# A change to a kernel

A Trainium2 kernel in Tile. Each change is traced through the code before it is run; then its result is given, and at the end why.

## The inputs

From the reference program:

~~~python
D_MODEL = 1024
BATCH = 1
SEQ = 256
DEPTH = 2
N_MIXERS = 2
N_A_LAYERS = (DEPTH + N_MIXERS - 1) // N_MIXERS
N_B_LAYERS = DEPTH // N_MIXERS
D_FF = 4 * D_MODEL
RMS_EPS = 1e-6
ROPE_THETA = 10000.0
N_MOD = 6
D_RNN = 1280
LRU_BLOCKS = 5
LRU_BLOCK = D_RNN // LRU_BLOCKS
CONV_WIDTH = 4
LRU_C = 8.0
N_HEADS = 16
HEAD_DIM = D_MODEL // N_HEADS
KV_DIM = HEAD_DIM
IDX_HEADS = 8
IDX_DIM = 64
TOPK_MAX = 256
Q_BLOCK = 128
B_WIDTHS = (N_HEADS * HEAD_DIM, KV_DIM, KV_DIM, IDX_HEADS * IDX_DIM, IDX_DIM, IDX_HEADS)
B_IN = sum(B_WIDTHS)
B_SPLITS = tuple(int(v) for v in np.cumsum(B_WIDTHS)[:-1])
GRID_W = 64
NA_HEADS = 8
NA_HEAD_DIM = 64
NA_WIN_ROWS = 8
NA_WIN_COLS = 16
NA_WIDTH = NA_HEADS * NA_HEAD_DIM
MLA_HEADS = 8
MLA_Q_RANK = 384
MLA_KV_RANK = 256
MLA_NOPE_DIM = 64
MLA_ROPE_DIM = 32
MLA_V_DIM = 64
MLA_WIDTH = MLA_HEADS * MLA_V_DIM
ROPE_BASE = 10000.0
N_EXPERTS = 16
EC_CAPACITY = 2
EXPERT_FF = 1024
PLE_DIM = 256
IN_COLS = sum(IN_SPLITS)
def setup_inputs(seed=0):
    out = dict(first_inputs(seed))
    for name, value in second_inputs(seed + 1).items():
        if name != "x":
            out[name + "_2"] = value
    return out
def setup_inputs(seed=0):
    import zlib
    import numpy as np
    out = dict(_drawn_inputs(seed))
    spreads = {}
    factors = {'norm_mix_g': 2.783,
     'norm_ffn_g': 2.921,
     'a_conv_b': 3.345,
     'a_gate_r_b': 8.0,
     'a_gate_i_b': 7.833,
     'b_q_norm_g': 8.0,
     'b_k_norm_g': 8.0,
     'norm_mix_2': 7.951,
     'na_rpb_2': 8.0,
     'mla_q_norm_2': 8.0,
     'mla_kv_norm_2': 8.0,
     'norm_moe_2': 7.766,
     'norm_ple_2': 8.0,
     'norm_final_2': 5.653}
    for name, (base, spread) in spreads.items():
        noise = np.random.default_rng([zlib.crc32(name.encode()), seed]).standard_normal(out[name].shape)
        drawn = base * np.exp(spread * noise) if base else spread * noise
        out[name] = __import__('jax').numpy.asarray(drawn.astype(out[name].dtype))
    for name, factor in factors.items():
        out[name] = (out[name] * factor).astype(out[name].dtype)
    return out
~~~

## The kernel

This version passes the check below. Parts that the changes do not touch are left out, as marked.

~~~python
from contextlib import ExitStack
import numpy as np
import concourse.bass as bass
import concourse.tile as tile
from concourse import mybir
from concourse._compat import with_exitstack
F32 = mybir.dt.float32
F32R = mybir.dt.float32r
AF = mybir.ActivationFunctionType
ALU = mybir.AluOpType
AX = mybir.AxisListType
PSUM = bass.MemoryType.PSUM
D = 1024
T = 256
NT = 2
# ... lines 16 to 35 left out
for _n, _w in (("ident", 128), ("iota", 32), ("mla_c", 64), ("mla_s", 64),
# ... lines 37 to 41 left out
def _constants():
# ... lines 43 to 46 left out
    put("ident", np.eye(128, dtype=np.float32))
# ... lines 48 to 124 left out
class Stream:
    def __init__(self, nc, slots, plan):
        self.nc, self.plan, self.free, self.own = nc, plan, list(slots), list(slots)
        self.at = 0
        self.where = {}
        self.want = 0
        self.held = []
        self.back = []
        self.pump()
    def pump(self):
        while self.free and self.at < len(self.plan):
            key, parts = self.plan[self.at]
            slot = self.free.pop(0)
            for view, src in parts:
                DMAK[self.nc.sync.dma_start(out=view(slot), in_=src).ins.name] = key
# ... lines 140 to 144 left out
        slot = self.where.pop(key)
        if any(slot is b for b in self.back):
            self.back = [b for b in self.back if b is not slot]
        elif self.want and any(slot is b for b in self.own):
# ... lines 149 to 157 left out
        out, self.held = self.held[:n], self.held[n:]
# ... lines 159 to 162 left out
    def give(self, slots):
        self.free += slots
        self.pump()
def V3(k, n, off=0):
    return lambda s: s[:, off:off + k * n].rearrange("p (k n) -> p k n", n=n)
def rows(src, k0, k):
    return src[k0 * 128:(k0 + k) * 128, :].rearrange("(k p) n -> p k n", p=128)
@with_exitstack
def body(ctx: ExitStack, tc, A, out, dbg=None):
    nc = tc.nc
    ve, sc, gp, pe = nc.vector, nc.scalar, nc.gpsimd, nc.tensor
    ctx.enter_context(tc.manual_schedule())
    fix = ctx.enter_context(tc.tile_pool(name="fix", bufs=1))
# ... lines 176 to 178 left out
    bankA = [psp.tile([128, 512], F32, name=f"psA{i}") for i in range(4)]
    bankW = [psp.tile([128, 512], F32, name=f"psW{i}") for i in range(4)]
    xt = fix.tile([128, NK, T], F32, name="xt")
    class Parts:
        def __init__(self, halves, part):
            self.halves, self.part = halves, part
        def __getitem__(self, at):
# ... lines 186 to 189 left out
            return self.halves[first // 4][p, slice(o, o + n) if isinstance(c, slice) else o, t]
    def tiles(name, dt, which=None):
        n, shape = {"act": (2, [128, NK, T + 2]), "act2": (2, [128, 8, T]), "spl": (LOOK + 1, [128, 2, SLOT // 2])}[name]
        ts = [fix.tile(shape, dt, name=f"{name}{i}") for i in (which or range(n))]
        if dt == F32:
            return [t.rearrange("p k n -> p (k n)")[:, 0:SLOT] for t in ts]
        return [Parts(ts, i) for i in range(2)] if name == "act2" else ts
    act, act2 = tiles("act", F32R), tiles("act2", F32R)
    misc = fix.tile([128, 5136], F32, name="misc")
# ... lines 199 to 211 left out
    spl = tiles("spl", F32R)
# ... lines 213 to 216 left out
        def matmul(self, *a, **k):
            r = _mm(*a, **k)
            counted["n"] = r.ins.name
            return r
        def transpose(self, *a, **k):
            r = _tr(*a, **k)
            counted["n"] = r.ins.name
            return r
    pe = PEC()
    MARKS.clear()
    def mark(nm):
        MARKS.append((nm, counted["n"]))
# ... lines 229 to 233 left out
    def psA():
        b = bankA.pop(0)
        bankA.append(b)
        return b
# ... lines 238 to 250 left out
    ident = C("ident")
# ... lines 252 to 254 left out
    def load_cols(key, src, c0, n):
        load(key, (V3(NK, n), src[:, c0:c0 + n].rearrange("(k p) n -> p k n", p=128)))
    def load_rows(key, src, k0, k):
        load(key, (V3(k, src.shape[1]), rows(src, k0, k)))
# ... lines 259 to 267 left out
    def load_k512(key, src, c0):
        for i in range(2):
            load(key + (i,), (V3(4, 512), src[512 * i:512 * i + 512, c0:c0 + 512].rearrange("(k p) n -> p k n", p=128)))
    def load_ffn(l, side=lambda j: None):
        for j in range(16):
            load_cols(("f1", l, j), A["ffn_w1"][l], 256 * j, 256)
# ... lines 274 to 286 left out
    def load_in(n, half):
        load_cols(("ain", n, half), A["a_w_in"][n], 256 * half, 256)
# ... lines 289 to 306 left out
    def ada_beside(j):
        for g, n0, n1 in ADA_AT:
            for k in range(NK):
                if j == (ada_step(n0, n1, 4 * k) if k < NBESIDE else n1) // 2 - 1:
                    load_ada_k(1, g, k)
    def ada_step(n0, n1, j):
        return n0 + j * (n1 - n0) // (4 * NBESIDE)
    load_ffn(0, ada_beside)
    for k in range(4):
        load_ada_k(1, 2, k)
    load_k512(("bin", 1), A["b_w_in"], 200)
    load_ada_k(1, 2, 4)
    load_cols(("bin", 0), A["b_w_in"], 0, 200)
    for i in range(2):
        load_k512(("bin", 2 + i), A["b_w_in"], 200 + 512 * (1 + i))
        load_ada_k(1, 2, 5 + i)
    load_ada_k(1, 2, 7)
    for i in range(4):
        load_rows(("bout", i), A["b_w_out"], 2 * i, 2)
    load_ffn(1)
    for l in range(2):
        w = A["w_in_2"][l]
        for k in range(2):
            load_cols(("naqk", l, k, 0), w, 512 * k, 256)
        load_k512(("nav", l), w, 1024)
        for k in range(2):
            load_cols(("naqk", l, k, 1), w, 512 * k + 256, 256)
        for i, n in enumerate((256, 256, 160)):
            load_cols(("lat", l, i), w, 1536 + 256 * i, n)
# ... lines 336 to 344 stand in the diff
        for i in range(4):
            load_rows(("wout", l, i), A["w_out_2"][l], 2 * i, 2)
        for e in range(16):
            if e == 12:
                load_rows(("plew", l), A["ple_w_2"][l], 0, 2)
            for nm in ("1", "3", "2"):
                for i in range(4):
                    load_rows(("moe" + nm, l, e, i), A[f"moe_w{nm}_2"][l, e], 2 * i, 2)
        for i in range(4):
            load_rows(("pleg", l, i), A["ple_gate_w_2"][l], 2 * i, 2)
    sc.dma_start(out=col, in_=A["cols"])
    sc.dma_start(out=con, in_=A["consts"][:, 0:NKEPT])
    gp.dma_start(out=xt, in_=A["xT"])
    st = Stream(nc, ring, plan)
    pieces = []
    def piece(key, view, last):
        pieces.append((key, view, last))
    def piece_cols(key, f, n, last, w=128):
        piece(key, lambda s: V3(NK, n)(s)[:, :, f * 128:f * 128 + w], last)
    def piece_row(key, i, last):
        piece(key, lambda s: s[:, i * 1024:i * 1024 + 1024].rearrange("p (k n) -> p k n", k=1), last)
    def pieces_cols(key):
        for f in range(2):
            piece_cols(key, f, 256, f == 1)
    def pieces_rows(key):
        for i in range(2):
            piece_row(key, i, i == 1)
    def pieces_k512(key):
        for i in range(2):
# ... lines 374 to 385 left out
    for what, n, *half in lru:
        if what == "in":
            pieces_cols(("ain", n, half[0]))
        elif what == "ri":
            pieces_gates(n)
        elif what == "out":
            pieces_rows(("aout", n))
    pieces_ffn(0)
    pieces_k512(("bin", 1))
    for i in range(4):
        piece(("bin", 0), lambda s, i=i: V3(NK, 200)(s)[:, 2 * i:2 * i + 2, :], i == 3)
    for i in range(2):
        pieces_k512(("bin", 2 + i))
    for i in range(4):
        pieces_rows(("bout", i))
    pieces_ffn(1)
    for l in range(2):
        def pieces_qk(j):
            for k in range(2):
                piece_cols(("naqk", l, k, j // 2), j % 2, 256, j % 2 == 1)
        pieces_qk(0)
        pieces_k512(("nav", l))
        for j in range(1, 4):
            pieces_qk(j)
        for i in range(2):
            pieces_cols(("lat", l, i))
        piece_cols(("lat", l, 2), 0, 160, False)
        piece_cols(("lat", l, 2), 1, 160, True, 32)
        for i, nf in enumerate((2, 1)):
            for f in range(nf):
# ... lines 416 to 424 stand in the diff
        for i in range(4):
            pieces_rows(("wout", l, i))
        barriers.add(len(pieces))
        for i in range(4):
            pieces_rows(("pleg", l, i))
    ready, buf_of, pinned = {}, {}, []
    low_by = {"eng": ve}
    pos = {"split": 0, "use": 0}
    def split_next():
        i = pos["split"]
        key, view, last = pieces[i]
        src = view(st.get(key))
        k, n = src.shape[1], src.shape[2]
        buf = spl.pop(0)
        spl.append(buf)
        h, lw = (buf[:, i, 0:k * n].rearrange("p (k n) -> p k n", n=n) for i in range(2))
        sc.activation(out=h, in_=src, func=AF.Copy)
        low_by["eng"].tensor_tensor(out=lw, in0=src, in1=h.bitcast(F32), op=ALU.subtract)
        if last:
            st.done(key)
        ready[i] = (h, lw)
        buf_of[i] = buf
        pos["split"] += 1
    def use_piece(key, lag=0, pin=False):
        i = pos["use"]
        assert pieces[i][0] == key, (pieces[i][0], key)
        while pos["split"] <= i:
            split_next()
        while pos["split"] < len(pieces) and pos["split"] < i + len(spl) - lag and pieces[pos["split"]][0] in st.where:
# ... lines 454 to 465 left out
    def look_ahead(n=LOOK + 1):
        i = pos["use"]
        while pos["split"] < len(pieces) and pos["split"] < i + n and pieces[pos["split"]][0] in st.where:
            split_next()
    def mm3(ps, s_hi, s_lo, m_hi, m_lo, first, last):
        pe.matmul(ps, s_hi, m_hi, start=first, stop=False)
        pe.matmul(ps, s_lo, m_hi, start=False, stop=False)
        pe.matmul(ps, s_hi, m_lo, start=False, stop=last)
    def ws(ps, key, rhs, c0=0, pc=None):
# ... lines 475 to 479 left out
    def wm(banks, key, lhs, k0, ktot, kl=None, pc=None):
# ... lines 481 to 483 left out
        for i in range(kk):
            k = k0 + i
            for tt in range(NT):
                xh = lhs[0][:, kl + i, tt * 128:tt * 128 + 128]
                xl = lhs[1][:, kl + i, tt * 128:tt * 128 + 128]
                for n, b in enumerate(banks[tt]):
# ... lines 490 to 492 left out
    def ws_multi(outs, keys, rhs, behind):
        pcs = [use_piece(k, i) for i, k in enumerate(keys)]
# ... lines 495 to 529 left out
    def last_rows(banks, keys, ms, stages, beside=None):
        pcs = [use_piece(k, i) for i, k in enumerate(keys)]
        def mm(p):
            for c in (2 * p, 2 * p + 1):
                for i, pc in enumerate(pcs):
# ... lines 535 to 551 left out
        sc.activation(out=t, in_=flatc(pair(xt, p)), func=AF.Square)
# ... lines 553 to 575 left out
    def stat():
        nst["ps"] = ps = psA() if nst.get("in_a") else psW()
        for tt in range(NT):
# ... lines 579 to 581 left out
        ve.tensor_scalar(out=v, in0=nst["ps"][:, 0:2], scalar1=1.0 / D, scalar2=EPS, op0=ALU.mult, op1=ALU.add)
        gp.tensor_tensor(out=rr, in0=v, in1=mhalf[:, 0:2], op=ALU.pow)
    def row_of_r():
        ps = nst["ps"]
        for tt in range(NT):
            pe.matmul(ps[:, 128 + 128 * tt:256 + 128 * tt], rr[:, tt:tt + 1].broadcast_to([128, 128]), ident,
                      start=True, stop=True)
        sc.activation(out=rb, in_=ps[:, 128:384], func=AF.Copy)
    def hi_of(dst, a):
        def f(p):
            for c in (2 * p, 2 * p + 1):
                sc.activation(out=dst[0][:, c, 0:T], in_=xt[:, c, :], func=AF.Copy, scale=a[:, c:c + 1])
        return f
    def lo_of(dst, a):
        def f(p):
            for c in (2 * p, 2 * p + 1):
                ve.scalar_tensor_tensor(out=dst[1][:, c, 0:T], in0=xt[:, c, :], scalar=a[:, c:c + 1],
                                        in1=dst[0][:, c, 0:T].bitcast(F32), op0=ALU.mult, op1=ALU.subtract)
        return f
    def raw(add, dst, a):
        hi, lo = hi_of(dst, a), lo_of(dst, a)
        def s0(p):
# ... lines 604 to 608 left out
        def s1(p):
# ... lines 610 to 612 left out
        return [s0, s1]
# ... lines 614 to 617 left out
    def shift_col(dst, b):
        h, lw = (d[:, :, T:T + 2] for d in dst)
        b2 = b.unsqueeze(2).broadcast_to([128, NK, 2])
        sc.activation(out=h, in_=b2, func=AF.Copy)
        ve.tensor_tensor(out=lw, in0=b2, in1=h.bitcast(F32), op=ALU.subtract)
    low = misc[:, 0:2048]
# ... lines 624 to 626 left out
    def normed(dst, a, b, pre):
        for p in range(4):
            pre(p)
            t = tmp()
            for u in range(2):
                c = 2 * p + u
                sc.activation(out=dst[0][:, c, 0:T], in_=z[:, c, :], func=AF.Identity, scale=a[:, c:c + 1], bias=b[:, c:c + 1])
                ve.tensor_scalar(out=t[:, T * u:T * u + T], in0=z[:, c, :], scalar1=a[:, c:c + 1], scalar2=b[:, c:c + 1],
                                 op0=ALU.mult, op1=ALU.add)
            ve.tensor_tensor(out=pair(dst[1], p), in0=t.rearrange("p (c t) -> p c t", t=T),
                             in1=pair(dst[0], p).bitcast(F32), op=ALU.subtract)
# ... lines 638 to 643 left out
    def split_to(hi, lo, ps, a=None):
        if a is None:
            sc.activation(out=hi, in_=ps, func=AF.Copy)
            ve.tensor_tensor(out=lo, in0=ps, in1=hi.bitcast(F32), op=ALU.subtract)
            return
        sc.activation(out=hi, in_=ps, func=AF.Copy, scale=a)
# ... lines 650 to 655 left out
    sc.activation(out=sig, in_=cond, func=AF.Sigmoid)
# ... lines 657 to 662 left out
    def ada_k(ps, l, g, k):
        w = st.get(("ada", l, g, k))
# ... lines 665 to 667 left out
        st.done(("ada", l, g, k))
# ... lines 669 to 674 left out
    def ada_fin(l, g, ps, t=None):
        if t is None:
            t = tmp()
            sc.activation(out=t, in_=ps, func=AF.Copy)
        pt = psW()
        for j in range(4):
            pe.transpose(pt[:, j * 128:j * 128 + 128], t[:, j * 128:j * 128 + 128], ident)
        ada_bias(l, g, pt.rearrange("p (j v q i) -> p v q j i", v=2, q=2, i=32)[:, :, :, :, 0])
    def ada_mm(l, g):
        ps = psW()
# ... lines 685 to 687 left out
    def ada_beside(acc, l, g, k, i):
        w = st.get(("ada", l, g, k))
# ... lines 690 to 695 left out
        elif k == 0:
            sc.activation(out=acc[:, sl], in_=w[:, sl], func=AF.Copy, scale=c)
        else:
            t = early[:, sl]
            sc.activation(out=t, in_=w[:, sl], func=AF.Copy, scale=c)
            gp.tensor_tensor(out=acc[:, sl], in0=acc[:, sl], in1=t, op=ALU.add)
        if i == 3:
            st.done(("ada", l, g, k))
    def ada_sum(acc, l, g):
        ps = keep_bank()
# ... lines 706 to 712 left out
        sc.activation(out=t, in_=ps, func=AF.Copy)
# ... lines 714 to 720 left out
    def ffn(l, side, stages):
# ... lines 722 to 724 left out
        banks = [psA() for _ in range(4)]
# ... lines 726 to 732 left out
        def f2(m, pc):
            for c in range(NK):
                wrow(banks, pc, c, [a[:, m % 8, :] for a in act2], False)
# ... lines 736 to 738 left out
        for n in range(32):
            ps = ps2 if n == 2 else f1(n)
            t = tmp()
            r, s = t[:, 0:T], t[:, T:2 * T]
            b = small(1)
            ve.tensor_tensor(out=r, in0=ps[:, 0:T], in1=rb, op=ALU.mult)
            ve.tensor_copy(b, ps[:, T:T + 1])
            side(n, 0)
            pc = use_piece(("f2", l, (n - 3) // 2)) if n >= 3 else None
            sc.activation(out=r, in_=r, func=AF.Relu, bias=b)
            slot = n % 8
            sc.activation(out=act2[0][:, slot, :], in_=r, func=AF.Square)
            side(n, 1)
            ve.tensor_tensor(out=s, in0=r, in1=r, op=ALU.mult)
            ve.tensor_tensor(out=act2[1][:, slot, :], in0=s, in1=act2[0][:, slot, :].bitcast(F32), op=ALU.subtract)
            if n >= 3:
                f2(n - 3, pc)
        f2(29, use_piece(("f2", l, 14)))
        last_rows(banks, [("f2", l, 15)] * 2, [[a[:, c, :] for a in act2] for c in (6, 7)],
                  stages(add_g(banks, modv(l, 5))), {4: lambda: look_ahead(3)})
    def second(l):
        s0, s1, s2, s3, s4 = st.take(5)
        if l == 0:
            st.give([low, early])
        na_z = misc[:, 2048:5120].rearrange("p (h e) -> p h e", h=8)
        gp.dma_start(out=misc[:, 2048:5120], in_=A["na_z"][l])
        wr = wrt[:, l, :].rearrange("p (k e) -> p k e", e=16)
        gm = VC("norm_moe_2", 8 * l, 8)
        naq_t = s0[:, 0:1024].rearrange("p (c t) -> p c t", t=T)
        nak_t = s0[:, 1024:2048].rearrange("p (c t) -> p c t", t=T)
        na_v = s1[:, 0:1024].rearrange("p (t d) -> p t d", t=NT)
# ... lines 770 to 777 stand in the diff
        krope = sml[:, 128:192].rearrange("p (t n) -> p t n", t=NT)
        mx = sml[:, 192:208].rearrange("p (h t) -> p h t", t=NT)
        rsum = sml[:, 208:224].rearrange("p (t h) -> p t h", t=NT)
        def evac_qk(ps, j, k):
            if k:
                ve.tensor_tensor(out=nak_t[:, j, :], in0=ps[:, 0:256], in1=rb, op=ALU.mult)
            else:
                ve.scalar_tensor_tensor(out=naq_t[:, j, :], in0=ps[:, 0:256], scalar=0.125, in1=rb,
                                        op0=ALU.mult, op1=ALU.mult)
        def f_qk(j, k, between=None):
            ps = psW()
            ws(ps[:, 0:256], ("naqk", l, k, j // 2), act)
            if between:
                between()
            evac_qk(ps, j, k)
        prob = {}
        na_pt = [s4[:, 512 * i:512 * i + 512] for i in range(4)]
        ml_pt = [x[:, o:o + 512] for x, o in ((misc, 4096), (misc, 4608), (s1, 0), (s1, 512))]
        def norm_p(h):
            t = prob[h].rearrange("p (t s) -> p t s", t=NT)
            ri = small(2)
            ve.reciprocal(ri, rsum[:, :, h])
            gp.tensor_tensor(out=t, in0=t, in1=ri.unsqueeze(2).broadcast_to([128, NT, 256]), op=ALU.mult)
        def na_s(h):
            o = 64 * (h % 2)
            ps = psA()
            for tt in range(NT):
                pe.matmul(ps[:, tt * 256:tt * 256 + 256], naq_t[o:o + 64, h // 2, tt * 128:tt * 128 + 128],
                          nak_t[o:o + 64, h // 2, :], start=True, stop=True)
            t = tmp()
            for tt in range(NT):
                sl = slice(256 * tt, 256 * tt + 256)
                e = 128 if tt == 0 else 0
                ve.tensor_tensor_reduce(out=t[:, sl], in0=ps[:, sl], in1=na_z[:, h, e:e + 256], scale=1.0,
                                        scalar=-3.0e38, op0=ALU.add, op1=ALU.max, accum_out=mx[:, h, tt:tt + 1])
            ve.tensor_scalar(out=mx[:, h, :], in0=mx[:, h, :], scalar1=-1.0, scalar2=None, op0=ALU.mult)
            for tt in range(NT):
                sl = slice(256 * tt, 256 * tt + 256)
                sc.activation(out=t[:, sl], in_=t[:, sl], func=AF.Exp, bias=mx[:, h, tt:tt + 1],
                              accum_out=rsum[:, tt, h:h + 1])
            prob[h] = t
            norm_p(h)
# ... lines 820 to 827 stand in the diff
            for tt in range(NT):
                sl = slice(256 * tt, 256 * tt + 256)
                sc.activation(out=t[:, sl], in_=ps[:, sl], func=AF.Exp, scale=96.0 ** -0.5, bias=mx[:, h, tt:tt + 1],
                              accum_out=rsum[:, tt, h:h + 1])
            prob[h] = t
            norm_p(h)
        def att_t(h, pts):
            t = prob.pop(h)
            ps = psW()
            for kc in range(2):
                for tt in range(NT):
                    pe.transpose(ps[:, kc * 256 + tt * 128:kc * 256 + tt * 128 + 128],
                                 t[:, tt * 256 + kc * 128:tt * 256 + kc * 128 + 128], ident)
            pt = pts[h % 4]
            if h % 2:
                ve.tensor_copy(pt, ps)
            else:
                sc.activation(out=pt, in_=ps, func=AF.Copy)
        def att_pv(j, val, pts, c):
            po = psW()
            for kc in range(2):
                for u in range(2):
                    h = 2 * j + u
                    pe.matmul(po[64 * u:64 * u + 64, 0:256], val(kc, h), pts[h % 4][:, kc * 256:kc * 256 + 256],
                              start=kc == 0, stop=kc == 1, tile_position=(0, 64 * u))
            split_to(act2[0][:, c, :], act2[1][:, c, :], po[:, 0:256])
        va = [[psA()], [psA()]]
        prob["va"] = va
        def f_nav(i):
            wm(va, ("nav", l, i // 2), act, 2 * i, 8)
        def v_evac():
            for tt in range(NT):
                sc.activation(out=na_v[:, tt, :], in_=va[tt][0], func=AF.Copy, scale=rr[:, tt:tt + 1])
        ssq = {}
        def f_lat(j):
# ... lines 863 to 865 left out
            split_to(act2[0][:, j, :], act2[1][:, j, :], ps[:, 0:256], g)
            t = s3[:, 256 * j:256 * j + 256]
# ... lines 868 to 871 left out
        def f_ss():
            ps = psW()
            for i, j in enumerate((2, 4)):
# ... lines 875 to 880 left out
            for i, n in enumerate((384, 256)):
# ... lines 882 to 887 left out
        def f_krope():
# ... lines 889 to 894 left out
            sc.activation(out=t[0:32, 0:256], in_=pk[0:32, 0:256], func=AF.Copy)
            ps = psW()
            for tt in range(NT):
                pe.transpose(ps[:, 32 * tt:32 * tt + 32], t[0:32, 128 * tt:128 * tt + 128], ident[0:32, 0:32])
# ... lines 899 to 902 left out
        def rope2(dst, src, tt, H, eng):
# ... lines 904 to 908 left out
            eng.tensor_tensor(out=t1, in0=src, in1=bc(mc[:, tt]), op=ALU.mult)
            for a in range(4):
                b = a ^ 1
                eng.tensor_tensor(out=t2[:, :, 8 * a:8 * a + 8], in0=src[:, :, 8 * b:8 * b + 8],
                                  in1=bc(ms[:, tt, 8 * a:8 * a + 8]), op=ALU.mult)
            eng.tensor_tensor(out=dst, in0=t1, in1=t2, op=ALU.add)
        def f_kpe():
            for tt in range(NT):
                kr = krope[:, tt, :].unsqueeze(1)
                rope2(kr, kr, tt, 1, gp)
                ve.tensor_copy(k_n[:, tt, :, 64:96], krope[:, tt, :].unsqueeze(1).broadcast_to([128, 8, 32]))
        qn_f = q_n.rearrange("p t h e -> p t (h e)")
        def up(ps, pc, c0, n, k):
            for tt in range(NT):
                for i in range(k):
                    lh = act2[0][:, c0 + i, tt * 128:tt * 128 + 128]
                    ll = act2[1][:, c0 + i, tt * 128:tt * 128 + 128]
                    mm3(ps[tt], lh, ll, pc[0][:, i, :], pc[1][:, i, :], i == 0, i == k - 1)
        def f_wq(f):
            ps = psW()
            up([ps[:, 0:256], ps[:, 256:512]], use_piece(("wq", l, f // 2)), 0, 256, 3)
            for tt in range(NT):
                sc.activation(out=qn_f[:, tt, 256 * f:256 * f + 256], in_=ps[:, 256 * tt:256 * tt + 256],
                              func=AF.Copy, scale=rsq[:, tt:tt + 1])
        def f_wkv(f):
            ps = [psW(), psW()]
            up(ps, use_piece(("wkv", l)), 3, 512, 2)
            for tt in range(NT):
                v = ps[tt].rearrange("p (h e) -> p h e", e=128)
                sc.activation(out=k_n[:, tt, 4 * f:4 * f + 4, 0:64], in_=v[:, :, 0:64], func=AF.Copy,
                              scale=rsq[:, 2 + tt:3 + tt])
                ve.tensor_scalar(out=ml_v[:, tt, 4 * f:4 * f + 4, :], in0=v[:, :, 64:128],
                                 scalar1=rsq[:, 2 + tt:3 + tt], scalar2=None, op0=ALU.mult)
        def f_rope_q():
# ... lines 943 to 961 stand in the diff
                             in1=rb.unsqueeze(1).broadcast_to([128, 2, T]), op=ALU.mult)
            sc.activation(out=d, in_=d, func=AF.Tanh, scale=0.5)
        class Pick:
            def __init__(self, part, order):
                self.part, self.order = part, order
# ... lines 967 to 973 stand in the diff
            pc = use_piece((nm, l, f // 2))
            ps = psW()
            for u in range(2):
                ws(ps[:, 256 * u:256 * u + 256], None, src, c0=128 * u, pc=pc)
            gf = g[:, 2 * f:2 * f + 2, :].rearrange("p c t -> p (c t)")
            ve.scalar_tensor_tensor(out=gf, in0=gf, scalar=1.0, in1=ps, op0=ALU.add, op1=ALU.mult)
            if nm == "mlao":
                af = ga[:, 2 * f:2 * f + 2, :].rearrange("p c t -> p (c t)")
                ve.tensor_tensor(out=gf, in0=gf, in1=af, op=ALU.add)
                g3 = g[:, 2 * f:2 * f + 2, :]
                sc.activation(out=pair(act[0], f), in_=g3, func=AF.Copy)
                ve.tensor_tensor(out=pair(act[1], f), in0=g3, in1=pair(act[0], f).bitcast(F32), op=ALU.subtract)
        def na_t(h):
            att_t(h, na_pt)
        def ml_t(h):
            att_t(h, ml_pt)
        def na_pv(j):
            att_pv(j, lambda kc, h: na_v[:, kc, 64 * h:64 * h + 64], na_pt, oa_at[j])
        def ml_pv(j):
            att_pv(j, lambda kc, h: ml_v[:, kc, h, :], ml_pt, ob_at[j])
        mark('na')
        ps = [psW(), psW()]
        pcs = [use_piece(("naqk", l, k, 0), k, True) for k in range(2)]
        for i in range(4):
            for k in (2 * i, 2 * i + 1):
                for j in range(2):
                    mm3(ps[j][:, 0:256], pcs[j][0][:, k, :], pcs[j][1][:, k, :], act[0][:, k, 0:T], act[1][:, k, 0:T],
                        k == 0, k == 7)
            if i == 3:
# ... lines 1003 to 1011 left out
        for k in range(2):
            evac_qk(ps[k], 0, k)
        f_qk(1, 1)
        v_evac()
        na_s(0)
        f_qk(2, 0)
        na_s(1)
        f_qk(2, 1)
        na_t(0)
        na_s(2)
        f_qk(3, 0)
        na_t(1)
        na_s(3)
        f_qk(3, 1)
        for h in range(1, 4):
            if h % 2:
                na_pv(h // 2)
            na_t(h + 1)
            na_s(h + 3)
            f_lat(h - 1)
        na_t(5)
        na_s(7)
        f_lat(3)
        na_pv(2)
        na_t(6)
        f_lat(4)
        mark('lat')
        f_krope()
        na_t(7)
        f_ss()
# ... lines 1042 to 1093 stand in the diff
            wrows(banks, ("wout", l, k // 2), [a[:, k, 0:T] for a in act])
        lps = psW()
        open_group(lps[:, 0:32])
        def add_o(p):
            x_ = flatc(pair(xt, p))
            ve.scalar_tensor_tensor(out=x_, in0=banks[p], scalar=0.5, in1=x_, op0=ALU.mult, op1=ALU.add)
            square_late(p)
        def logits(p):
            for k in (2 * p, 2 * p + 1):
                for tt in range(NT):
                    pe.matmul(lps[:, 16 * tt:16 * tt + 16], xt[:, k, tt * 128:tt * 128 + 128], wr[:, k, :],
                              start=False, stop=k == 7 and tt == 1)
                if k in (4, 6):
                    stat_late(p)
        last_rows(banks, [("wout", l, 3)] * 2, [[a[:, c, 0:T] for a in act] for c in (6, 7)], [add_o, logits])
        rstd()
        plain = tiles("act", F32)
        more = tiles("spl", F32)
        st.give(more)
        extra += more
        dump(4 + 3 * l)
        mark('router')
        lg = small(32).rearrange("p (t e) -> p t e", t=NT)
        nm_ = small(2)
        rs = small(2)
        aff = sml[:, 384:416].rearrange("p (t e) -> p t e", t=NT)
        psv = lps[:, 0:32].rearrange("p (t e) -> p t e", t=NT)
        ve.tensor_reduce(out=nm_, in_=psv, axis=AX.X, op=ALU.max)
        ve.scalar_tensor_tensor(out=nm_, in0=nm_, scalar=-1.0, in1=rr, op0=ALU.mult, op1=ALU.mult)
        for tt in range(NT):
# ... lines 1124 to 1127 left out
        ps = psW()
        for tt in range(NT):
            pe.transpose(ps[0:16, tt * 128:tt * 128 + 128], aff[:, tt, :], ident)
        xn = plain[0][:, 0:2048].rearrange("p (t d) -> p t d", t=NT)
        for tt in range(NT):
            for n in range(2):
                px = psA()
                for c in range(4):
                    pe.transpose(px[:, 128 * c:128 * c + 128], xt[:, 4 * n + c, 128 * tt:128 * tt + 128], ident)
                sc.activation(out=xn[:, tt, 512 * n:512 * n + 512], in_=px, func=AF.Copy, scale=rr[:, tt:tt + 1])
        extra.append(flatc(xt))
        st.give(extra[-1:])
# ... lines 1140 to 1142 left out
        src = ps[0:16, 0:256]
        for _ in range(4):
            ve.max(out=mx8[0:16], in_=src)
            ve.match_replace(out=af_t, in_to_replace=mx8[0:16], in_values=src, imm_value=-1.0)
            src = af_t
# ... lines 1148 to 1152 left out
        ps = psW()
        for tt in range(NT):
            pe.transpose(ps[:, 16 * tt:16 * tt + 16], sl_[:, tt * 128:tt * 128 + 128], ident[0:16, 0:16])
        slot = small(32).rearrange("p (t e) -> p t e", t=NT)
# ... lines 1157 to 1164 left out
        o4 = misc[:, 4096:5120]
# ... lines 1166 to 1176 left out
        def scatter_mat(g):
# ... lines 1178 to 1184 left out
            for tt in range(NT):
                pe.transpose(ps[:, 128 * tt:128 * tt + 128], t[:, 128 * tt:128 * tt + 128], ident)
# ... lines 1187 to 1193 left out
        for e in range(16):
            mark(f'e{e}')
            g, el = e // 4, e % 4
            if e == 15:
# ... lines 1198 to 1200 left out
                for tt in range(NT):
                    sl = slice(128 * tt, 128 * tt + 128)
                    ve.tensor_scalar(out=dg[:, sl], in0=ident, scalar1=rms[:, tt:tt + 1], scalar2=None, op0=ALU.mult)
            ph = psW()
            for j, nm in enumerate(("1", "3")):
                for i in range(4):
                    key = ("moe" + nm, l, e, i)
                    w = V3(2, 1024)(st.get(key))
# ... lines 1209 to 1213 left out
                    st.done(key)
# ... lines 1215 to 1227 left out
            for j in range(2):
                pe.transpose(ps[:, 128 * j:128 * j + 128], hs[:, 256 + 128 * j:384 + 128 * j], ident)
            ht = tmp()
            sc.activation(out=ht[:, 0:256], in_=ps[:, 0:256], func=AF.Copy)
            po = psW()
            for i in range(4):
                key = ("moe2", l, e, i)
                w = V3(2, 1024)(st.get(key))
# ... lines 1236 to 1241 left out
                st.done(key)
                if e == 15:
                    add_x(4 + i)
            for q in range(4):
                if q % 2:
                    ve.tensor_copy(o4[32 * el:32 * el + 32, 256 * q:256 * q + 256], po[32 * q:32 * q + 32, 0:256])
                else:
                    sc.activation(out=o4[32 * el:32 * el + 32, 256 * q:256 * q + 256], in_=po[32 * q:32 * q + 32, 0:256],
                                  func=AF.Copy)
            if e == 12:
                st.hold(2)
            if e == 13:
                st.reclaim(extra + [low] * l)
            if e == 14 and l == 0:
                st.hold(3)
            if el == 3:
                if g == 0:
                    banks = [psA() for _ in range(4)]
# ... lines 1260 to 1263 left out
                if e == 15:
                    act[:], act2[:], spl[:] = tiles("act", F32R), tiles("act2", F32R), tiles("spl", F32R)
# ... lines 1266 to 1268 left out
                    def ple_in(p):
                        for c in (2 * p, 2 * p + 1):
                            sc.activation(out=act[0][:, c, 0:T], in_=chunk(banks, c), func=AF.Copy, scale=gple[:, c:c + 1])
# ... lines 1272 to 1278 left out
            if e == 13:
                hold = st.take(2)
# ... lines 1281 to 1283 left out
                w = V3(2, 1024)(st.get(("plew", l)))
                for p in range(4):
# ... lines 1286 to 1291 left out
                    sc.activation(out=flatc(pair(pw, p)), in_=ps, func=AF.Copy, scale=0.5)
                st.done(("plew", l))
# ... lines 1294 to 1315 left out
        else:
            nf = VC("norm_final")
            po = [[psA(), psA()], [psA(), psA()]]
            fx = misc[:, 0:2048].rearrange("p (c t) -> p c t", t=T)
# ... lines 1320 to 1324 left out
            def fin_c(p):
                if p >= 2:
                    stat_late(p)
                for c in (2 * p, 2 * p + 1):
                    for tt in range(NT):
                        pe.transpose(po[tt][c // 4][:, 128 * (c % 4):128 * (c % 4) + 128],
                                     fx[:, c, 128 * tt:128 * tt + 128], ident)
# ... lines 1332 to 1334 left out
            ot = misc[:, 2048:4096].rearrange("p (t d) -> p t d", t=NT)
            for n in range(2):
                for tt in range(NT):
# ... lines 1338 to 1340 left out
                    else:
                        sc.activation(out=o_, in_=po[tt][n], func=AF.Copy, scale=r)
                    nc.sync.dma_start(out=out[tt * 128:tt * 128 + 128, 512 * n:512 * n + 512], in_=o_)
        nst["in_a"] = False
        if l == 0:
            st.held += hold
        else:
            st.give(hold)
# ... lines 1349 to 1357 left out
    sc.activation(out=tb_, in_=tb_, func=AF.Exp)
# ... lines 1359 to 1374 left out
    st.hold(4)
# ... lines 1376 to 1393 left out
    held = st.take(4)
# ... lines 1395 to 1401 left out
    bx = Chunks(0, [misc[:, 0:2048], misc[:, 2048:3072]])
    bg, br_, bi_ = Chunks(0, held), Chunks(10, held), Chunks(20, held)
    xbp = [misc[:, 4096 + 520 * i:4616 + 520 * i].rearrange("p (c t) -> p c t", t=T + 4) for i in range(2)]
# ... lines 1405 to 1407 left out
    banks = [psA() for _ in range(4)]
    open_banks(banks)
    hT2 = [[a[:, 2 * i:2 * i + 2, :] for a in act2] for i in range(4)]
# ... lines 1411 to 1413 left out
    def lru_g1(n):
# ... lines 1415 to 1417 left out
        sc.activation(out=gbf, in_=pss["g"], func=AF.Copy)
        sc.activation(out=t, in_=gbf, func=AF.Square)
# ... lines 1420 to 1424 left out
        sc.activation(out=z, in_=z, func=AF.Tanh, scale=float(np.sqrt(2.0 / np.pi)))
        ve.scalar_tensor_tensor(out=gbf, in0=z, scalar=1.0, in1=gbf, op0=ALU.add, op1=ALU.mult)
    def lru_ri(n, g):
        pc = use_piece(("ag", n))
        ps = psW()
        for f in range(2):
            ws(ps[:, f * 256:f * 256 + 256], None, hT2[n % 2], c0=f * 128, pc=pc)
        dst = br_ if g == 0 else bi_
        for f in range(2):
            c = 2 * n + f
            sc.activation(out=dst(c)[:, 0, :], in_=ps[:, f * 256:f * 256 + 256], func=AF.Tanh, scale=0.5,
# ... lines 1436 to 1450 left out
        sc.activation(out=r_, in_=r_, func=AF.Sqrt)
# ... lines 1452 to 1460 left out
    def lru_y(n):
        y = hT2[2 + n % 2]
        sc.activation(out=y[0], in_=bg(2 * n, 2), func=AF.Copy, scale=0.25)
# ... lines 1464 to 1469 left out
    def lru_evac(n):
        if n == 0:
            for f in range(2):
                sc.activation(out=xbp[0][:, f, 4:4 + T], in_=two[f][:, 0:T], func=AF.Copy)
            return
        sc.activation(out=xbp[n % 2][:, :, 4:4 + T], in_=pss[0].rearrange("p (c t) -> p c t", t=T), func=AF.Copy)
# ... lines 1476 to 1491 left out
    def lru_xc(n):
        h = hT2[n % 2]
        sc.activation(out=h[0], in_=bx(2 * n, 2), func=AF.Copy)
        ve.tensor_tensor(out=h[1], in0=bx(2 * n, 2), in1=h[0].bitcast(F32), op=ALU.subtract)
    zbuf = [held[3][:, 1536:2048], misc[:, 2560:3072]]
# ... lines 1497 to 1558 left out
    st.give(held)
    dump(0)
    mark('ffn0')
    acc = misc[:, 0:2048]
    acc_t = []
    def ada_side(n, at):
# ... lines 1565 to 1574 left out
        if n == 24 and at:
            st.hold(3)
    def last0(add):
        def s0(p):
            add(p)
            square_late(p)
        return [s0]
# ... lines 1582 to 1590 left out
    at = [3584]
    dup, dup2 = take_cols(misc, at, NT, 2, 64), take_cols(misc, at, NT, 2, 64)
    gq = take_cols(misc, at, 128)
    cq, sq, ck, sk = [take_cols(misc, at, NT, 64) for _ in range(4)]
    wv, m8 = take_cols(misc, at, NT, 8), take_cols(misc, at, NT, 8)
    rq, rsum, tmx = [take_cols(misc, at, NT, 16) for _ in range(3)]
    vq = take_cols(misc, at, NT, 8)
    kvr, kv2, kv3 = [take_cols(misc, at, 2) for _ in range(3)]
# ... lines 1599 to 1617 left out
    held = st.take(3)
# ... lines 1619 to 1634 left out
    s0, s1, s2 = held
    q_n = s0.rearrange("p (t h e) -> p t h e", t=NT, e=64)
    o_n = s0.rearrange("p (t d) -> p t d", t=NT)
    q_t = z
    diag = misc[:, 0:2048].rearrange("p (t h s) -> p t h s", t=NT, h=8)
    relu = {}
    qi_n = s1[:, 0:1024].rearrange("p (t h e) -> p t h e", t=NT, e=64)
    qi_t = s1[:, 1024:2048].rearrange("p (c t) -> p c t", t=T)
    p_buf = [s1[:, 384 * i:384 * i + 384] for i in range(4)]
    pt_buf = [misc[:, 2048 + 384 * i:2432 + 384 * i] for i in range(4)]
    at = [0]
    kk_n = take_cols(s2, at, NT, 256)
    k_t, ki_t = take_cols(s2, at, T), take_cols(s2, at, T)
    work = take_cols(s2, at, NT, T)
    def rope(dst, src, c, s, H, eng=ve):
# ... lines 1650 to 1654 left out
        eng.tensor_tensor(out=t1, in0=src, in1=bc(c), op=ALU.mult)
        eng.tensor_tensor(out=t2[:, :, 0:32], in0=src[:, :, 32:64], in1=bc(s[:, 0:32]), op=ALU.mult)
        eng.tensor_tensor(out=t2[:, :, 32:64], in0=src[:, :, 0:32], in1=bc(s[:, 32:64]), op=ALU.mult)
        eng.tensor_tensor(out=dst, in0=t1, in1=t2, op=ALU.add)
# ... lines 1659 to 1661 left out
    def k_side(i):
        if i == 0:
# ... lines 1664 to 1667 left out
            for h in range(8):
                if h % 2:
                    sc.activation(out=diag[:, 1, h, :], in_=ident, func=AF.Copy, scale=wv[:, 1, h:h + 1])
                else:
                    ve.tensor_scalar(out=diag[:, 1, h, :], in0=ident, scalar1=wv[:, 1, h:h + 1], scalar2=None, op0=ALU.mult)
            for h in range(8):
                gp.tensor_scalar(out=diag[:, 0, h, :], in0=ident, scalar1=wv[:, 0, h:h + 1], scalar2=None, op0=ALU.mult)
# ... lines 1675 to 1688 left out
    bi = [[psA()], [psA()]]
    for i in range(4):
        wm(bi, ("bin", 1, i // 2), act, 2 * i, 8)
    for tt in (1, 0):
        rope(qi_n[:, tt], bi[tt][0].rearrange("p (h e) -> p h e", e=64), dc[:, tt], dsn[:, tt], 8)
    ada_k(ab, 1, 2, 4)
    bk = [[psA()], [psA()]]
    for i in range(4):
        wm(bk, ("bin", 0), act, 2 * i, 8)
    for tt in range(NT):
        sc.activation(out=kk_n[:, tt, 0:200], in_=bk[tt][0][:, 0:200], func=AF.Copy)
    k_side(0)
    def k_transposes(i):
        ps = psW()
        for tt in range(NT):
            pe.transpose(ps[:, tt * 128:tt * 128 + 128], (dup, dup2)[i][:, tt].rearrange("p u n -> p (u n)"), ident)
        sc.activation(out=(ki_t, k_t)[i], in_=ps[:, 0:256], func=AF.Copy)
    def heads_t(dst, src, c2):
        ps = psW()
        for c in range(2):
            for tt in range(NT):
                h = 4 * c2 + 2 * c
                pe.transpose(ps[:, c * 256 + tt * 128:c * 256 + tt * 128 + 128],
                             src[:, tt, h:h + 2, :].rearrange("p h e -> p (h e)"), ident)
        sc.activation(out=flat2(dst[:, 2 * c2:2 * c2 + 2, :]), in_=ps, func=AF.Copy)
# ... lines 1714 to 1716 left out
        ps = psW()
# ... lines 1718 to 1723 left out
        sc.activation(out=t, in_=ps[:, 0:n], func=AF.Relu, scale=0.125)
# ... lines 1725 to 1728 left out
    def select(beside):
        tiles = [(tt, work[:, tt, 0:span(tt)], score[:, 256 - 256 * tt:256 - 256 * tt + span(tt)],
                  causal[:, tt, 0:span(tt)]) for tt in (1, 0)]
        for tt, w, sc_, ca in tiles:
            ve.tensor_tensor(out=w, in0=sc_, in1=ca, op=ALU.add)
        for i in range(8):
            for tt, w, sc_, ca in tiles:
                ve.max(out=m8[:, tt], in_=w)
            for tt, w, sc_, ca in tiles:
                ve.match_replace(out=w, in_to_replace=m8[:, tt], in_values=w, imm_value=-3.0e38)
            beside(i)
        for tt, w, sc_, ca in tiles:
            ve.tensor_scalar(out=w, in0=w, scalar1=-2.0e38, scalar2=NEG, op0=ALU.is_gt, op1=ALU.mult)
        for tt, w, sc_, ca in tiles:
            ve.tensor_tensor(out=w, in0=w, in1=ca, op=ALU.add)
    def q_evac(hh, ps):
        sq_ = [tmp() for _ in range(NT)]
        for tt in range(NT):
            sc.activation(out=q_n[:, tt, 8 * hh:8 * hh + 8].rearrange("p h e -> p (h e)"), in_=ps[tt][0], func=AF.Copy)
# ... lines 1748 to 1750 left out
        for tt in range(NT):
            ve.tensor_reduce(out=rq[:, tt, 8 * hh:8 * hh + 8], in_=sq_[tt].rearrange("p (h e) -> p h e", e=64),
                             axis=AX.X, op=ALU.add)
    def q_rope(hh, tts=range(NT), eng=ve):
        for tt in tts:
            src = q_n[:, tt, 8 * hh:8 * hh + 8]
            rope(src, src, cq[:, tt], sq[:, tt], 8, eng)
    rqv = rq.rearrange("p t (u h) -> p t u h", u=2)
    def q_norm(hh):
        for tt in range(NT):
# ... lines 1761 to 1764 left out
    bq = [[psA()], [psA()]]
# ... lines 1766 to 1787 left out
    bq1 = [[psA()], [psA()]]
# ... lines 1789 to 1797 left out
    for c2 in range(2):
        heads_t(q_t, q_n, c2)
    mark('dsa_att')
    def dsa_s(j):
        ps = [psW(), psW()]
        for tt in (1, 0):
            sl = slice(0, 256) if tt else slice(256, 384)
            for u in range(2):
                o = 64 * u
                pe.matmul(ps[u][:, sl], q_t[o:o + 64, j, tt * 128:tt * 128 + 128], k_t[o:o + 64, 0:span(tt)],
# ... lines 1808 to 1829 left out
    def dsa_t(j):
        for u in range(2):
# ... lines 1832 to 1834 left out
            for i in range(3):
                pe.transpose(ps[:, 128 * i:128 * i + 128], t[:, 128 * i:128 * i + 128], ident)
            if u:
                sc.activation(out=pt_buf[h % 4], in_=ps[:, 0:384], func=AF.Copy)
            else:
                ve.tensor_copy(pt_buf[h % 4], ps[:, 0:384])
    def dsa_pv(j):
        po = psW()
        for tt, kcs in ((1, (0, 1)), (0, (0,))):
# ... lines 1844 to 1849 left out
        split_to(act2[0][:, j, :], act2[1][:, j, :], po[:, 0:256])
    ob = [psA() for _ in range(4)]
    ada_k(ab, 1, 2, 6)
    for j in range(10):
# ... lines 1854 to 1858 left out
        if j == 2:
            at_ = early[:, 0:512]
            sc.activation(out=at_, in_=ab, func=AF.Copy)
# ... lines 1862 to 1868 left out
        if j == 3:
            heads_t(q_t, q_n, 2)
        if j == 5:
            heads_t(q_t, q_n, 3)
# ... lines 1873 to 1882 left out
        if 3 <= j < 9:
            wrows(ob, ("bout", (j - 3) // 2), [a[:, j - 3, :] for a in act2])
# ... lines 1885 to 1887 left out
    last_rows(ob, [("bout", 3)] * 2, [[a[:, c, :] for a in act2] for c in (6, 7)],
              raw(add_g(ob, modv(1, 2)), act, fA))
    st.give(held)
    dump(2)
    mark('ffn1')
    def side1(n, at):
        if n == 25 and at:
            st.hold(5)
# ... lines 1896 to 1918 left out
~~~

## The check

Each version is built for the chip and then run in the instruction-level simulator with its race detector on. The run must end, and the outputs must be finite and agree with the reference within bounds. A version can fail by a data race, a semaphore race, a deadlock, NaN or inf, wrong values, a read of memory that it has not written, or a refusal by the build. The simulator fills memory that was never written with NaN and refuses most reads of bytes that still belong to an earlier tile. Tile gives a tile its slot at its first write; tiles of one tag take their slots in the order in which the code first writes them, while other ready work may be reordered; a deadlock over slots is found when the kernel is built. The race detector takes semaphore waits and drains, with what follows from them, as order. Queue order serves between TensorE's matmuls and transposes, except in the row-tile case below; on another engine it does not order a compute instruction's write after an earlier compute instruction's read, whatever the distance. It also counts as data races, when nothing orders them, two engines on one PSUM bank and 32-partition quadrant, reads included; two matmuls from different row tiles of one tiling mode into one bank and quadrant; and two Pool instructions in which different Q7 cores both read or both write the same 16 partitions, the cores being counted from each operand's start partition. A wait on an engine's compute instruction covers its earlier compute instructions. Most reads of SBUF or PSUM bytes last written under another tensor's name are refused, padding included.

## Change 1, to the kernel above

~~~diff
--- before.py
+++ after.py
@@ -336,9 +336,9 @@
         for i, n in enumerate((512, 256)):
             load(("wq", l, i), (V3(3, n), A["mla_wq_up_2"][l][:, 512 * i:512 * i + n].rearrange("(k p) n -> p k n", p=128)))
         load_rows(("wkv", l), A["mla_wkv_up_2"][l], 0, 2)
-        for i in range(8):
-            load_cols(("gate", l, i), w, 2208 + 256 * i, 256)
-        for nm in ("na", "mla"):
+        for u, nm in enumerate(("na", "mla")):
+            for i in range(4 * u, 4 * u + 4):
+                load_cols(("gate", l, i), w, 2208 + 256 * i, 256)
             for i in range(2):
                 load((nm + "o", l, i), (V3(4, 512), A[f"w_{nm}_o_2"][l][:, 512 * i:512 * i + 512]
                                         .rearrange("(k p) n -> p k n", p=128)))
@@ -416,9 +416,9 @@
                 piece(("wq", l, i), lambda s, f=f, n=256 * nf: V3(3, n)(s)[:, :, f * 256:f * 256 + 256], f == nf - 1)
         for f in range(2):
             piece(("wkv", l), lambda s, f=f: V3(2, 1024)(s)[:, :, f * 512:f * 512 + 512], f == 1)
-        for i in range(8):
-            pieces_cols(("gate", l, i))
-        for nm in ("nao", "mlao"):
+        for u, nm in enumerate(("nao", "mlao")):
+            for i in range(4 * u, 4 * u + 4):
+                pieces_cols(("gate", l, i))
             for i in range(2):
                 for f in range(2):
                     piece((nm, l, i), lambda s, f=f: V3(4, 512)(s)[:, :, f * 256:f * 256 + 256], f == 1)
@@ -770,8 +770,7 @@
         ml_v = s1[:, 1024:2048].rearrange("p (t h e) -> p t h e", t=NT, e=64)
         q_n = s2[:, 0:1536].rearrange("p (t h e) -> p t h e", t=NT, e=96)
         k_n = s3[:, 0:1536].rearrange("p (t h e) -> p t h e", t=NT, e=96)
-        q_t = s4[:, 0:2048].rearrange("p (h t) -> p h t", t=T)
-        k_t = misc[:, 2048:4096].rearrange("p (h t) -> p h t", t=T)
+        qk_t = [x.rearrange("p (w h t) -> p w h t", w=2, t=T) for x in (s4, misc[:, 2048:4096])]
         ga = s0[:, 0:2048].rearrange("p (c t) -> p c t", t=T)
         gb = s2[:, 0:2048].rearrange("p (c t) -> p c t", t=T)
         rsq = sml[:, 96:100]
@@ -820,8 +819,8 @@
         def ml_s(h):
             ps = psA()
             for tt in range(NT):
-                pe.matmul(ps[:, tt * 256:tt * 256 + 256], q_t[0:96, h, tt * 128:tt * 128 + 128],
-                          k_t[0:96, h, :], start=True, stop=True)
+                q, k = (qk_t[h // 4][0:96, w, h % 4, :] for w in range(2))
+                pe.matmul(ps[:, tt * 256:tt * 256 + 256], q[:, tt * 128:tt * 128 + 128], k, start=True, stop=True)
             t = tmp()
             ve.tensor_reduce(out=mx[:, h, :], in_=ps.rearrange("p (t s) -> p t s", t=NT), axis=AX.X, op=ALU.max)
             ve.tensor_scalar(out=mx[:, h, :], in0=mx[:, h, :], scalar1=-(96.0 ** -0.5), scalar2=None, op0=ALU.mult)
@@ -943,19 +942,23 @@
             for tt in range(NT):
                 pe_ = q_n[:, tt, :, 64:96]
                 rope2(pe_, pe_, tt, 8, gp)
-        def f_qkt(src, dst, h2):
-            ps = psA()
-            for h in range(2):
-                for tt in range(NT):
-                    o = h * 256 + tt * 128
-                    pe.transpose(ps[0:96, o:o + 128], src[:, tt, 2 * h2 + h, :], ident)
-            sc.activation(out=dst[0:96, 2 * h2:2 * h2 + 2, :].rearrange("p h t -> p (h t)"), in_=ps[0:96, :], func=AF.Copy)
-        def f_gate(i):
+        def f_qkt(h2):
+            for w, src in enumerate((q_n, k_n)):
+                ps = psA()
+                for h in range(2):
+                    for tt in range(NT):
+                        o = h * 256 + tt * 128
+                        pe.transpose(ps[0:96, o:o + 128], src[:, tt, 2 * h2 + h, :], ident)
+                h = 2 * (h2 % 2)
+                sc.activation(out=qk_t[h2 // 2][0:96, w, h:h + 2, :].rearrange("p h t -> p (h t)"), in_=ps[0:96, :], func=AF.Copy)
+        def f_gate(i, between=None):
             dst = ga if i < 8 else gb
             ps = psW()
             for u in range(2):
                 ws(ps[:, 256 * u:256 * u + 256], ("gate", l, i // 2), act)
                 i += 1
+                if between and u == 0:
+                    between()
             j = (i - 2) % 8
             d = dst[:, j:j + 2, :]
             ve.tensor_tensor(out=d, in0=ps.rearrange("p (c t) -> p c t", t=T),
@@ -967,7 +970,7 @@
             def __getitem__(self, at):
                 p, c, t = at
                 return self.part[p, self.order[c], t]
-        oa_at, ob_at = (5, 6, 7, 0), (1, 2, 3, 4)
+        oa_at, ob_at = (5, 6, 7, 4), (0, 1, 2, 3)
         oa, ob = [Pick(a, oa_at) for a in act2], [Pick(a, ob_at) for a in act2]
         def f_out(nm, f):
             src, g = (oa, ga) if nm == "nao" else (ob, gb)
@@ -1042,52 +1045,56 @@
         f_kpe()
         for i in range(3):
             f_wq(i)
-        na_pv(3)
         f_rope_q()
         for i in range(2):
             f_wkv(i)
         mark('mla')
         f_gate(0)
-        f_qkt(q_n, q_t, 0)
-        f_qkt(k_n, k_t, 0)
+        na_pv(3)
+        f_qkt(0)
         f_gate(2)
         ml_s(0)
-        f_qkt(q_n, q_t, 1)
-        f_qkt(k_n, k_t, 1)
+        f_qkt(1)
         ml_s(1)
         f_gate(4)
-        f_qkt(q_n, q_t, 2)
-        f_qkt(k_n, k_t, 2)
+        f_qkt(2)
         ml_t(0)
         ml_s(2)
         f_gate(6)
-        f_qkt(q_n, q_t, 3)
-        f_qkt(k_n, k_t, 3)
-        st.give([s3])
+        f_qkt(3)
         ml_t(1)
         ml_s(3)
+        st.give([s3, s4])
+        extra = [misc[:, 2048:4096]]
         for h in range(4, 8):
-            f_gate(2 * h)
+            if h < 6:
+                f_out("nao", 2 * h - 8)
+                f_out("nao", 2 * h - 7)
+            else:
+                f_gate(2 * h - 4)
+            if h == 6:
+                extra += tiles("act2", F32, [1])
+                act2[0].halves[1] = None; act2[1].halves[1]=None
+                st.give(extra[-1:])
             ml_t(h - 2)
             if h % 2 == 0:
                 ml_pv(h // 2 - 2)
             ml_s(h)
-        extra = [misc[:, 2048:4096]]
-        st.give([s4] + extra)
-        f_out("nao", 0)
+        st.give(extra[0:1])
+        f_gate(12)
         ml_t(6)
-        ml_pv(2)
-        f_out("nao", 1)
         ml_t(7)
-        f_out("nao", 2)
-        ml_pv(3)
-        st.give([s1])
-        f_out("nao", 3)
+        def last_pv():
+            ml_pv(2)
+            ml_pv(3)
+            st.give([s1])
+        f_gate(14, last_pv)
         mark('o')
         for f in range(4):
             f_out("mlao", f)
+        extra += tiles("act2", F32, [0])
         extra += tiles("act2", F32)
-        st.give([s0, s2] + extra[1:])
+        st.give([s0, s2] + extra[-1:])
         banks = [psA() for _ in range(4)]
         open_banks(banks)
         for k in range(6):
~~~

### Trace

**Step 1, hunks in order.**
- Plan: per layer, loads become gate 0–3, nao 0–1, gate 4–7, mlao 0–1.
- Pieces: the same reorder for the split queue.
- `qk_t`: two [128, 2, 4, 256] views, `s4` for heads 0–3 and `misc[:, 2048:4096]` for heads 4–7. These replace `q_t` and `k_t`.
- `ml_s`: takes q and k from `qk_t[h // 4]`.
- `f_qkt(h2)`: does q and k in one call. `f_gate` gains `between`.
- `oa_at` becomes (5, 6, 7, 4) and `ob_at` becomes (0, 1, 2, 3).
- Main sequence: `na_pv(3)` moves after `f_wkv`. The nao outputs move into h = 4, 5. `s3, s4` are given after `ml_s(3)`. A new F32 tile with tag act21 is given at h = 6. The `misc` half is given after the loop, and `ml_pv(2)`, `ml_pv(3)` run inside `f_gate(14)`. At the end an act20 tile is added, the line `extra += tiles("act2", F32)` stays, and `extra[-1:]` is given.

**Step 2, key order.** `use_piece` asserts `pieces[i][0] == key`.
- The calls `f_gate(0)`, `(2)`, `(4)`, `(6)` use gate 0 to 3.
- h = 4 and h = 5 call nao with f = 0, 1 and then 2, 3, which are keys 0, 0, 1, 1.
- h = 6 gives `f_gate(8)` with key 4, h = 7 gives `f_gate(10)` with key 5, then 12 and 14 use 6 and 7, and mlao follows.

This equals the pieces list, and the plan has the same order.

**Step 3, `qk_t` shapes.** Elsewhere `s0.rearrange("p (t h e) -> p t h e", t=NT, e=64)` serves 16 heads, so a slot is 2048 wide. 2048 = 2·4·256, so h = 4 for both views.
- `f_qkt(0)` writes h 0:2 of `qk_t[0]`, and `f_qkt(1)` writes 2:4.
- `f_qkt(2)` and `f_qkt(3)` fill `qk_t[1]` the same way.
- `ml_s(5)` reads `qk_t[1][0:96, w, 1, :]`, which `f_qkt(2)` wrote.

Both matmul operands start at partition 0 with K = 96, and the output is 256 columns of one bank. The Trainium skill's PSUM page limits a matmul output to one 2 KiB bank of 512 fp32 columns, so this is legal.

**Step 4, is `s4` or `misc` overwritten early?** `na_pt` lies in `s4`. Heads 6 and 7 are read by `na_pv(3)`, which still precedes `f_qkt(0)`, the first new writer. `na_z` in `misc` 2048:5120 was last read by `na_s(7)`, long before `f_qkt(2)`. `ml_pt` starts at `misc` 4096, clear of `qk_t[1]`.

**Step 5, act2 channels.** `up` reads channels 0–2 for wq and 3–4 for wkv. `na_pv(3)` now writes channel 4, and it comes after both `f_wkv` calls. `ml_pv(0)` writes channel 0 at h = 4, after the wq reads. `halves[first // 4]` puts channels 4–7 (all of oa) in `halves[1]` and 0–3 (all of ob) in `halves[0]`. The lines between are left out, but the index is printed.

**Step 6, gives before the last loop.** `s3` holds `k_n`, last read by `f_qkt(3)`. `s4` holds heads 0–3, last read by `ml_s(3)`. Both precede `st.give([s3, s4])`. `gb` in `s2` is first written at h = 6, after `f_qkt(3)` read `q_n`. `misc` 2048:4096 is given after `ml_s(7)`. `s1` is given inside `last_pv`, after `ml_pv(3)` read `ml_v` and `ml_pt`. The two `psW()` calls inside `f_gate(14)` take two other banks of four, so the gate's bank is not reused.

**Step 7, first act21 swap at h = 6.** `tiles("act2", F32, [1])` makes a new tile A under tag act21 in a pool with `bufs=1`. The old F32R half was last read by `f_out("nao", 3)` at h = 5. `st.give(extra[-1:])` puts A in the ring. `pump` loops `while self.free and self.at < len(self.plan)` and issues a `dma_start` into each free slot, so A is written there and takes the act21 slot. That is sound by itself.

**Step 8, the end of the attention part.** Does anything make act21 again while A is still in the ring? The after-version reads:
- `extra += tiles("act2", F32, [0])`
- `extra += tiles("act2", F32)`
- `st.give([s0, s2] + extra[-1:])`

The second line was not removed. With `which=None` it runs over `range(2)`. The list becomes `misc`, A (act21), B (act20), C (act20), E (act21). `extra[-1:]` is E, not B. So E, a second F32 tile of tag act21, is given to the ring while A is there, and neither act20 tile is given.

**Step 9, is A free by then?** A left the ring's free list at h = 6 with a load. Two cases cover what may follow.
- Its key has not yet been consumed. Then its reader (`st.get(key)` and the split or matmul) comes later in the code.
- Its key was consumed by one of gates 4–7 or mlao. Then `st.done` returns A, and the plan still has 4 wout and 192 moe loads for this layer, so it is filled again. The body of `done` is left out; the named exceptions are `back` and `want`. The first printed `st.reclaim(extra ...)` of this layer is at e == 13, and no printed `st.hold` stands between h = 6 and the give.

Either way A carries weights whose reads come after the give of E.

**Step 10, what E's first write needs.** `st.give` pumps at once: `s0`, `s2`, then E receive the next plan entries, with plenty of plan left. E's first write needs the single act21 slot. That slot is released only after all accessors of A, which include its later refills (`st.done`, then `pump`'s `nc.sync.dma_start`) and their reads, and under `tc.manual_schedule()` those refills follow E's load on the same queue. E's load waits for A's release, and A's release waits for instructions behind E's load. This is a circular wait on a one-buffer tag. It first arises in layer 0, on every schedule.

**Step 11, remaining places.** `st.reclaim(extra + [low] * l)` now names B and C, which were never in the ring. The body of `reclaim` is left out, so whether it asserts is not decided here. The `act2[:] = tiles("act2", F32R)` line at e == 15 comes too late to matter for the cycle.

**Step 12, weighing.** The reorder, the `qk_t` split and the channel moves hold up. The kept line `extra += tiles("act2", F32)` is the fault: two live ring tiles share one act21 slot. The forecast is a slot deadlock, most likely found by the build. A refusal from an unseen check in `reclaim`, or a read of another tile's bytes, is the lesser possibility.

Verdict before the run: it deadlocks (chance of passing: 4 in 100).

### Result

The version deadlocked.

~~~text
DeadlockException: Deadlock detected!
Tile act21_8383 (needed by I-8386, InstDMACopy from kernel.py::139) is waiting for a slot of tag 'act21' (without tag= or offset=, a tile's tag is its name) of pool 'fix' (bufs=1); all of that tag's slots are held by act21_8032.
If the tiles on a line above must be live at the same time, raise bufs= for their tag or give some of them another tag.
  line 1922, in kernel: with _tile.TileContext(nc) as tc:
~~~

## Trying a fix

Steps 8 and 10 found this fault: act21_8032 is tile A, given at h == 6, and act21_8383 is E from the kept line `extra += tiles("act2", F32)`, waiting at I-8386 with bufs=1. The repair must leave one act21 tile and hand over act20.

~~~diff
--- before.py
+++ after.py
@@ -1094,5 +1094,4 @@
             f_out("mlao", f)
         extra += tiles("act2", F32, [0])
-        extra += tiles("act2", F32)
         st.give([s0, s2] + extra[-1:])
         banks = [psA() for _ in range(4)]
~~~

With the line gone, `extra` holds the `misc` half, the act21 tile and one act20 tile, so `extra[-1:]` is act20, whose F32R half was last read by `f_out("mlao", 3)`. The ring regains the same slots as before the change, and `st.reclaim` names only slots that were given. The remaining risk is a fault the build hid, such as a race or a wait caused by the earlier gives; steps 2 to 6 speak against one. Chance of passing: 88 in 100.

The patched version passed the check.

The run confirms that the deadlock is gone and that no other checked fault shows; the patched version was not run on a chip. The patch cures the fault and gives up no overlap and no part of the change. Giving `extra[2:3]` would also hand over an act20 tile, but `st.reclaim` would still name tiles never given to the ring. No run tested that.

## Why change 1 failed

Pool `fix` is made with `bufs=1`, so each of its tags has one slot, and a second tile of a tag must wait for the last use of the first.

The earlier kernel also had `extra += tiles("act2", F32)`. There neither half had been given to the ring before, and `extra[1:]` named one tile of each tag.

On a chip. The build stops while the instructions are being ordered, so no program exists and nothing reaches a chip.

The trace in hindsight. The trace reached the cause, with a slip that does not touch it: step 9 counts gates 4–7 and mlao among the keys that tile A may carry, but at h == 6, before A is made, `f_gate(8)` has used up gate 4 and the keys up to mlao are already loaded. Step 8 decided it, and step 10 gave the circular wait.

Step 10's layer 0 fits, but the message prints no layer. Step 9 rested partly on the left-out body of `done`; the message settles that doubt, since an earlier act21 tile still held the slot. Step 11 left open whether `reclaim` accepts tiles that were never in the ring. The patched version has no such tiles: what `extra` holds there after the mlao outputs is all given.

To carry over. When a change splits one handover of single-buffer tiles into parts made at different times, unroll every remaining creation of those tags and count what each list slice then names: a second tile of a tag whose first is still in a load ring waits for readers written later.
